# A change to a kernel

A Trainium2 kernel in raw Bass. Each change is traced through the code before it is run; then its result is given, and at the end why.

## The inputs

From the reference program:

~~~python
D_MODEL = 1024
BATCH = 1
SEQ = 512
DEPTH = 2
NSA_HEADS = 8
NSA_KV_HEADS = 2
NSA_GROUP = NSA_HEADS // NSA_KV_HEADS
HEAD_DIM = 64
ROPE_DIMS = HEAD_DIM // 4
ROPE_THETA = 500000.0
CMP_BLOCK = 32
CMP_STRIDE = 16
CMP_HIDDEN = 2 * HEAD_DIM
SLC_BLOCK = 64
SLC_TOPK = 16
WINDOW = 512
Q_BLOCK = 128
SLC_Q_CHUNK = 32
NSA_WIDTH = NSA_HEADS * HEAD_DIM
KV_WIDTH = NSA_KV_HEADS * HEAD_DIM
S5_WIDTH = 256
S5_GROUP_CH = 16
S5_GROUPS = S5_WIDTH // S5_GROUP_CH
S5_STATE = 64
N_BRANCHES = 2
N_EXPERT_GROUPS = 4
EXPERTS_PER_GROUP = 8
N_EXPERTS = N_EXPERT_GROUPS * EXPERTS_PER_GROUP
EXPERT_TOP_K = 2
EXPERT_FF = 512
MOE_BLOCK = 128
RMS_EPS = 1e-6
NEG_BIG = -1e30
IN_COLS = NSA_WIDTH + 6 * KV_WIDTH + 3 * NSA_HEADS + S5_WIDTH + N_BRANCHES * D_MODEL
kernel_name = 'hybrid_nsa_s5_hiermoe_trunk'
~~~

The reference program's inputs, by name, type and shape:

~~~text
x: float32 [1, 512, 1024]
positions: int32 [1, 512]
norm_mix: float32 [2, 1024]
norm_ffn: float32 [2, 1024]
w_in: float32 [2, 1024, 3608]
q_gain: float32 [2, 64]
k_gain: float32 [2, 64]
cmp_k_pos: float32 [2, 32, 64]
cmp_k_w1: float32 [2, 2048, 128]
cmp_k_w2: float32 [2, 128, 64]
cmp_v_pos: float32 [2, 32, 64]
cmp_v_w1: float32 [2, 2048, 128]
cmp_v_w2: float32 [2, 128, 64]
s5_a_re: float32 [2, 16, 64]
s5_a_im: float32 [2, 16, 64]
s5_log_dt: float32 [2, 16]
s5_b_re: float32 [2, 16, 64, 16]
s5_b_im: float32 [2, 16, 64, 16]
s5_c_re: float32 [2, 16, 16, 64]
s5_c_im: float32 [2, 16, 16, 64]
s5_d: float32 [2, 256]
s5_glu: float32 [2, 256, 512]
proj_nsa: float32 [2, 512, 1024]
proj_s5: float32 [2, 256, 1024]
w_out: float32 [2, 1024, 1024]
router_group: float32 [2, 1024, 4]
router_group_bias: float32 [2, 4]
router_expert: float32 [2, 1024, 32]
router_expert_bias: float32 [2, 32]
expert_gate: float32 [2, 32, 1024, 512]
expert_up: float32 [2, 32, 1024, 512]
expert_down: float32 [2, 32, 512, 1024]
~~~

## The kernel

This version passes the check below. Parts that the changes do not touch are left out, as marked.

~~~python
from contextlib import ExitStack
import itertools
import numpy as np
import concourse.bass as bass
from concourse import mybir
F32 = mybir.dt.float32
I32 = mybir.dt.int32
BF16 = mybir.dt.bfloat16
ALU = mybir.AluOpType
ACT = mybir.ActivationFunctionType
AX = mybir.AxisListType
P = 128
D = 1024
S = 512
NT = S // P
KD = D // P
DEPTH = 2
HEADS = 8
KVH = 2
GRP = HEADS // KVH
DH = 64
HALF = 8
NCMP = 31
# ... lines 24 to 28 left out
S5J = S // S5L
CH = 2 * SCH
NE = 32
# ... lines 32 to 41 left out
CW = 256
TWO_PI = 2 * np.pi
PI_1 = 6.28125
PI_2 = float(np.float32(np.float64(int((TWO_PI - PI_1) * 2 ** 21)) / 2 ** 21))
PI_3 = float(np.float32(TWO_PI - PI_1 - PI_2))
PI_MAX = 3.1415925
ROUND = 12582912.0
GATES = [0, 1, 2, 3, 8, 9, 10, 11, 12, 13, 14, 15, 4, 5, 6, 7]
CHUNKS = ([("w_in", C_Q, KD, CW), ("w_in", C_Q + CW, KD, CW), ("w_in", C_KS, KD, CW), ("w_in", C_U, KD, CW),
           ("w_in", C_KC, KD, CW)]
          + [("w_in", C_GA + CW * (g // 2), KD, CW) for g in GATES[::2]]
# ... lines 53 to 65 stand in the diff
GROUPS += [x for t in range(NT) for x in (("tq", t), ("tk", t))]
GROUPS += [("hid", 0), ("th", 0), ("cmp", 0), ("cmp", 1), ("tkc", 0)]
GIDX = {g: i for i, g in enumerate(GROUPS)}
NBANK = 3
S5B = 3
# ... lines 71 to 84 stand in the diff
FILL_LAST = 2
FILL_AT = [8] + [6] * 11 + [2, 6] * 4 + [2, 2, 6, 2]
NEAR = [(t, half) for t in range(4) for half in range(2)]
NEAR_BANK = [4, 0, 6, 2]
def fill_steps():
    at = list(itertools.accumulate(x for n in FILL_AT for x in (n, FILL_LAST)))
    ends = [e - FILL_AHEAD for e in itertools.accumulate(fill_cost(g) for g in FILL)]
    return [next((n for n, d in enumerate(at) if d >= e), len(at)) for e in ends]
FILL_STEP = fill_steps()
GATE_S5_AT = FILL_STEP[FIDX[("z", 3)]] // 2 + 1
HALF_SUMS = [(j, n, k) for j, n in PRODUCTS for k in range({1: 0, 5: 2}.get(n, 1))]
SUM_AT = {x: i + 1 for i, x in enumerate(HALF_SUMS)}
def fills_ending(step):
    return [i for i in range(FILLED, len(FILL)) if FILL_STEP[i] == step]
def product_at(j, n):
    return PRODUCTS.index((j, n))
def fast_done(j):
    return FIDX[("fast", product_at(j, 3) // 2)] + 1
def tanh_at(step):
    return [j for j in range(FAST) if FILL_STEP[fast_done(j) - 1] + 3 == step]
def sums_through(g):
    return max(i for x, i in SUM_AT.items() if x[:2] in PRODUCTS[2 * g:2 * g + 2])
# ... lines 107 to 109 left out
def head_cols(i):
    return slice((NCMP + 1) * i, (NCMP + 1) * (i + 1))
# ... lines 112 to 115 left out
def trunk(nc, a, out):
    with ExitStack() as ctx:
# ... lines 118 to 127 left out
        hT = sb("hT", [P, KD, S])
        raw = h
        mergedT = hT
        spare_slot = sb("spare_slot", [P, KD * FF])
        KB = 256
        arena = sb("arena", [P, 130 * KB])
        decay = sb("decay", [P, NST])
        def view(at_kb, *shape):
            n = int(np.prod(shape))
            v = arena[:, int(at_kb * KB):int(at_kb * KB) + n]
# ... lines 138 to 142 left out
        slots += [view(k, KD * FF) for k in (64, 80)] + [hT.rearrange("p k s -> p (k s)")]
# ... lines 144 to 146 left out
        KINDS = ("gate", "up", "down")
# ... lines 148 to 171 left out
        gates = view(32, 16, S)
        qT = view(64, GRP, S)
        kT = view(72, 2, S)
        w_last = view(64, KD, CW + 24)
        k2 = view(76, 2, KVH, S // 2)
        w1 = view(82, 2, 16, P)
        prob = view(76, 2, GRP, S)
        pT = view(92, 4, S)
        oT = view(100, GRP, S)
# ... lines 181 to 188 left out
        vcs = view(126, 2, P)
        kcT = view(127, KVH, NCMP + 1)
# ... lines 191 to 195 left out
        us5 = view(110, NST, S5J)
        sT = view(110, 2, S)
        rot_c, rot_s = (view(114 + 4 * i, NST, S5J) for i in range(2))
        zval, zsig = (view(114 + 4 * i, 2, S) for i in range(2))
        gT = view(122, 2, S)
        sq = view(122, D)
        spare = spare_slot
        w_glu = spare[:, D:2 * D].rearrange("p (k n) -> p k n", k=2)
        bbt = spare[:, 2 * D:2 * D + 512].rearrange("p (i t c) -> p i t c", i=4, t=NST)
        sbm = spare[:, 2 * D + 512:2 * D + 768].rearrange("p (i t c) -> p i t c", i=2, t=NST)
        toep = spare[:, 0:D].rearrange("p (t i c) -> p t i c", t=NST, i=S5L)
# ... lines 207 to 212 stand in the diff
        xT = view(96, 2, KD, P)
        rt = view(104.25, 8, NE)
        lg = view(105.25, NT, NR)
        row_root = view(106, NT, NROOT)
        junk = view(112, 512)
        slot_hot = view(107, 2, 2, P)
        pair_hot = view(109, 2, 2, P)
        ident = sb("ident", [P, P])
        causal = h[:, 0, 0:P]
        before = h[:, 2, 0:P]
        before_h = sb("before_h", [P, P], BF16)
# ... lines 224 to 272 left out
        halves = sb("halves", [P, 2, NT])
        slot_root = halves[:, 0, 0:1]
        MAXR = S // CAP
        x_rows = nc.dram_tensor("x_rows", (S, D + NROOT), F32, kind="Internal").ap()
        y_rows = nc.dram_tensor("y_rows", (2 * S, D), F32, kind="Internal").ap()
        cnt = sb("cnt", [P, 13])
        rounds = sb("rounds", [P, 2], I32)
        bank = ctx.enter_context(nc.psum_tensor("bank", [P, 8, 512], F32))
# ... lines 281 to 301 left out
        for n in ("sums", "mean", "root", "h", "tr", "hT"):
# ... lines 303 to 305 left out
        pj_done = sem("pj_done")
# ... lines 307 to 317 left out
        states_ready = sem("states_ready")
# ... lines 319 to 321 left out
        fill_done = sem("fill_done")
        fill_evac = sem("fill_evac")
        half_sum = sem("half_sum")
        w_sums = sem("w_sums")
        h_sums = sem("h_sums")
        gate_ready = sem("gate_ready")
# ... lines 328 to 335 left out
        kv_zero = sem("kv_zero")
# ... lines 337 to 384 left out
        y_ready = sem("y_ready", "exp")
        y_out = sem("y_out", "exp")
        half_done = sem("half_done", "exp")
        comb_step = sem("comb_step", "exp")
        y_tok = [sem(f"y_tok{i}", "exp") for i in range(NT)]
        act_chain = sem("act_chain")
        dve_chain = sem("dve_chain")
        N_POOL = 21
        N_IDENT = 9
        EMPTY = 4096
        N_ROUTE_IN = 16 * 6
        N_MIX_IN = 16 * (4 + 2 + 2 + 1)
        N_DVE_CONST = 5
        def last_use(c):
            if c < 3:
                return pj_done, GIDX[("tok", c + 2, NT - 1)] + 1
            if c < 5:
# ... lines 402 to 407 stand in the diff
        LOW, HIGH = slice(0, KD // 2), slice(KD // 2, KD)
        EARLY, LATE = slice(0, S // 2), slice(S // 2, S)
        def fast_weights(j):
            w, (s1, s2, s4) = fast_w[j % 2], fast_s[j % 2]
            one, two = slice(0, P), slice(P, 2 * P)
            return dict(a11=w[:, LOW, one], a12=w[:, HIGH, one], a21=w[:, LOW, two], a22=w[:, HIGH, two],
                        s1=s1, s2=s2, s3=w[:, LOW, two], s4=s4)
# ... lines 415 to 421 stand in the diff
            return GATES[2 * (PLAIN + j)]
        HALVES = (EARLY, LATE)
        def product(j, n):
            i = product_at(j, n)
            return fast_p[i // 2 % 2][:, HALVES[i % 2]]
        class Chain:
            def __init__(self, eng, s):
                self.eng, self.s, self.n = eng, s, 0
            def __call__(self, ins):
                ins.then_inc(self.s, 1)
                self.n += 1
# ... lines 433 to 452 left out
        def ring_count(c):
            return sum(16 * HEADS if CHUNKS[i][0] == "proj_nsa" else 16 for i in range(c + 1) if RING_AT[i] == RING_AT[c])
        block = ctx.enter_context(nc.Block())
        @block.gpsimd
        def _(pool):
# ... lines 458 to 480 left out
            step(pool.memset(ones_h[:, :], 1.0))
            step(pool.memset(qstat[:, :, :], 1.0))
            pool.wait_ge(pool_const, n[0])
            step(pool.tensor_copy(ident_h[:, :], ident[:, :]))
            step(pool.tensor_copy(causal_h[:, :], causal[:, :]))
            step(pool.tensor_copy(cmpmask_h[:, :, :], cmpmask[:, :, :]))
            step(pool.tensor_copy(before_h[:, :], before[:, :]))
            step(pool.tensor_copy(iota_f[:, :], iota_i))
            step(pool.tensor_copy(row_f[:, :, :], row_i))
            assert n[0] == N_POOL
            pool.sem_inc(mix_clear, 1)
# ... lines 492 to 500 stand in the diff
                    m = fast_gates(j)
                    first, second = gates[:, m, :], gates[:, m + 1, :]
                    i = product_at(j, n)
                    p = product(j, n)
                    pool.wait_ge(fill_evac, FIDX[("fast", i // 2)] + 1)
                    if n in (7, 3):
                        pool.wait_ge(half_sum, SUM_AT[j, {7: 6, 3: 5}[n], 0])
                    elif n in (4, 5):
                        pool.wait_ge(half_sum, SUM_AT[j, 7, 0])
                    if n == 6:
                        r = add(first[:, LATE], product(j, 1), p)
                    elif n == 2:
                        r = add(first[:, EARLY], product(j, 1), p)
                    elif n == 7:
                        r = add(second[:, LATE], first[:, LATE], p)
                    elif n == 4:
                        r = add(second[:, EARLY], second[:, LATE], p)
                    elif n == 5:
                        add(first[:, LATE], first[:, LATE], p).then_inc(half_sum, 1)
                        r = add(second[:, LATE], second[:, LATE], p)
                    else:
                        r = add(first[:, LATE], first[:, LATE], p)
                    r.then_inc(half_sum, 1)
                def group_sums(g):
                    for j, n in PRODUCTS[2 * g:2 * g + 2]:
                        if n != 1:
                            half_sums(j, n)
                def weight_sum(j, n):
                    w = fast_weights(j)
                    if n == 1:
                        c = C_FAST + j
                        pool.wait_ge(ring_in[RING_AT[c]], ring_count(c))
                    if n in (2, 4):
                        pool.wait_ge(w_sums, 4 * j + n - 1)
                    if n == 4:
                        pool.wait_ge(w_sums, 4 * j + 2)
# ... lines 537 to 546 stand in the diff
                            weight_sum(j + 1, (6, 7, 5, 3).index(n) + 1)
                def gather(idx):
                    pool.indirect_dma_start(xrow, None, x_rows[:, :], bass.IndirectOffsetOnAxis(ap=idx, axis=0),
                                            bounds_check=S - 1, oob_is_err=False).then_inc(rows_in, 16)
                def scatter(idx):
                    pool.indirect_dma_start(y_rows[:, :], bass.IndirectOffsetOnAxis(ap=idx, axis=0), yslot, None,
                                            bounds_check=2 * S - 1, oob_is_err=False).then_inc(y_out, 16)
                pool.wait_ge(table_ready, 1)
                pool.wait_ge(x_out, 32 * NT)
                gather(table[:, 1, 0:1])
                pool.wait_ge(xg_ready, 4)
                gather(table[:, 1, 1:2])
# ... lines 559 to 589 left out
        def _(sp):
            sp.dma_start(x[:, 0, :], a["x"][0][0:P, :]).then_inc(x_tile[0], 16)
            with sp.Fori(0, DEPTH) as l:
                def small(s, dst, src):
                    sp.dma_start(dst, src, allow_slow_non_contiguous=True).then_inc(s, 16)
                def weights(c):
# ... lines 596 to 598 left out
                    dst = ring[RING_AT[c]].rearrange("p (k n) -> p k n", k=k)
                    if name == "proj_nsa":
                        src = lay(name, l)[:, col:col + n].rearrange("(j g d) n -> j d g n", j=KVH, g=GRP)
                        for j in range(KVH):
                            for g in range(GRP):
                                sp.dma_start(dst[DH * j:DH * j + DH, g, :], src[j, :, g, :]).then_inc(ring_in[RING_AT[c]], 16)
                    else:
                        src = lay(name, l)[:, col:col + n].rearrange("(k p) n -> p k n", p=P)
                        sp.dma_start(dst, src).then_inc(ring_in[RING_AT[c]], 16)
# ... lines 608 to 658 left out
                def freed(i):
                    return {"gate": gate_free, "up": up_free}[KINDS[i % 6 // 2]]
                sp.wait_ge(o_evac, 8)
                for c in range(2):
                    cols = slice(512 * c, 512 * c + 512)
# ... lines 664 to 710 left out
        def _(pe):
            def chunk(c):
                pe.wait_ge(ring_in[RING_AT[c]], ring_count(c))
                return ring[RING_AT[c]].rearrange("p (k n) -> p k n", k=CHUNKS[c][2])
            def turn(t):
                pe.wait_ge(norm["mix", "h"], t + 1)
                for q in range(2):
                    i = 2 * t + q
                    if i >= 4:
                        pe.wait_ge(norm["mix", "hT"], i - 3)
# ... lines 721 to 724 left out
            def mm(dst, pairs, tap=None):
                for i, (w, m) in enumerate(pairs):
                    r = pe.matmul(dst, w, m, start=(i == 0), stop=(i == len(pairs) - 1))
                    if tap is not None and i >= len(pairs) - 4:
                        s5_step(("s5k", tap + i - (len(pairs) - 4)))
                return r
            filled = [0, 0]
            def fast_product(j, n, k):
                if n == 1 and k == 0:
                    chunk(C_FAST + j)
                elif n == 6 and k == 0:
# ... lines 736 to 751 stand in the diff
                    kind, m = FILL[i]
                    if k == 0 and i:
                        pe.wait_ge(fill_evac, i)
                    if kind == "fast":
                        r = fast_product(*PRODUCTS[2 * m + k // (KD // 2)], k % (KD // 2))
                        each = 1
                    else:
                        if kind == "gate":
                            w = chunk(5 + GATES.index(m) // 2)
                            lhs, rhs, n = w[:, k, P * (m % 2):P * (m % 2) + P], hT[:, k, :], KD
                        else:
                            pe.wait_ge(gelu_done, 2)
                            lhs, rhs, n = w_glu[:, k, P * m:P * m + P], gT[:, k, :], 2
                        r = pe.matmul(bank[:, FB, :], lhs, rhs, start=(k == 0), stop=(k == n - 1))
                        each = 2
                    last = (k + 1) * each == fill_cost(FILL[i])
                    if last:
                        r.then_inc(fill_done, 1)
                    filled[:] = [i + 1, 0] if last else [i, k + 1]
                    cost -= each
            def group(g, tap=None):
                i = GIDX[g]
# ... lines 774 to 777 left out
                if kind == "tok" and g[1] == 2:
                    pe.wait_ge(norm["mix", "hT"], 2 * g[2] + 2)
                if kind == "u":
                    w = chunk(3)
                    r = mm(b, [(w[:, k, P * g[1]:P * g[1] + P], hT[:, k, :]) for k in range(KD)])
                elif kind in ("kc", "vc"):
                    w = chunk(4)
                    o = P * (kind == "vc")
                    r = mm(b, [(w[:, k, o:o + P], hT[:, k, :]) for k in range(KD)], tap)
                elif kind == "tok" and g[1] == 5:
                    pe.wait_ge(last_in, 16)
                    r = mm(b[:, 0:CW + 24], [(hT[:, k, P * g[2]:P * g[2] + P], w_last[:, k, :]) for k in range(KD)])
                elif kind == "tok":
                    w = chunk(g[1] - 2)
                    r = mm(b[:, 0:CW], [(hT[:, k, P * g[2]:P * g[2] + P], w[:, k, :]) for k in range(KD)], tap)
                elif kind == "hid":
# ... lines 794 to 801 left out
                    for m in range(CSTR):
# ... lines 803 to 806 left out
                        if m == CSTR - 1:
                            r.then_inc(pj_done, 1)
                        fill(2)
                    return
                elif kind == "th":
                    pe.wait_ge(pj_evac, GIDX[("hid", 0)] + 1)
                    r = pe.transpose(b[:, 0:P], ghid[:, :], ident[:, :])
                elif kind == "cmp":
                    pe.wait_ge(pj_evac, GIDX[("th", 0)] + 1)
# ... lines 816 to 824 left out
                elif kind == "tq":
# ... lines 826 to 829 left out
                elif kind == "tk":
                    t = g[1]
                    for k in range(2):
                        o = 512 + 256 * k
                        r = pe.transpose(b[:, P * k:P * k + P], raw[:, t, o:o + P], ident[:, :])
                elif kind == "tkc":
                    pe.wait_ge(kcn_ready, 1)
                    r = pe.transpose(b[:, 0:NCMP], kcn[0:NCMP, :], ident[0:NCMP, 0:NCMP])
                r.then_inc(pj_done, 1)
            def s5_step(g):
# ... lines 840 to 847 left out
                elif kind == "s5l":
# ... lines 849 to 856 left out
                elif kind == "s5k":
# ... lines 858 to 866 left out
                elif kind == "s5v":
                    pe.wait_ge(s5_mat, 6)
                    pe.wait_ge(taps_ready, 10)
                    pe.wait_ge(pj_evac, GIDX[("u", 1)] + 1)
# ... lines 871 to 877 left out
                else:
                    pe.wait_ge(states_ready, 2)
                    for k, i in [(s // S5L, s % S5L) for s in range(g[1], g[2])]:
                        cols = slice(S5J * i, S5J * i + S5J)
# ... lines 882 to 892 left out
            def scores(n):
                qt, gp, br = UNITS[n]
                nk = NCMP if br == CMPB else P * (qt + 1)
                if br == CMPB:
                    if n:
                        pe.wait_ge(exp_done, 4 * (n - 1) + 1)
                    for g in range(2):
                        pe.matmul(bank[:, 0, 64 * g:64 * g + 64], qT[:, 2 * gp + g, P * qt:P * qt + P],
                                  kcT.rearrange("p j c -> p (j c)"), start=(g == 0), stop=False)
# ... lines 902 to 905 left out
                for i in range(4):
                    g, j = 2 * gp + i // 2, i % 2
                    pe.wait_ge(exp_done, 4 * n if UNITS[n - 1][2] == CMPB and i == 0 else 4 * (n - 1) + i + 1)
                    rows = slice(DH * j, DH * j + DH)
# ... lines 910 to 913 left out
            def values(n):
# ... lines 915 to 927 left out
                def add_tile(kt):
                    c = c0 + kt
                    pe.wait_ge(evac_dve if kt % 2 else evac_act, copied(n, kt))
                    if br == CMPB:
                        for g in range(2):
                            r = pe.matmul(bank[:, 6, P * g:P * g + P], vcs[:, g, :], pT[:, c % 4, 0:P], start=(g == 0), stop=False)
                    else:
                        for j in range(KVH):
                            v = raw[:, kt, 640 + 256 * (br - 1) + DH * j:640 + 256 * (br - 1) + DH * j + DH]
# ... lines 937 to 994 left out
            def prefix(t):
                pe.wait_ge(member_ready, t + 1)
                dst = bank[:, 6 + t % 2, 64:64 + NE]
                for i in range(t):
                    pe.matmul(dst, ones_h[:, :], member[:, i, :], start=(i == 0), stop=False)
                r = pe.matmul(dst, before_h[:, :], member[:, t, :], start=(t == 0), stop=True)
# ... lines 1001 to 1047 left out
            def experts(l):
# ... lines 1049 to 1057 left out
                def both(dst, moving, first, cols, n, half=None, second_half=None):
                    for k in range(n) if half is None else range(n // 2 * half, n // 2 * half + n // 2):
                        if k == n // 2 and second_half is not None:
                            wait_reg(pe, xg_ready, second_half)
                        for e in range(2):
                            w = slot_of(first + e)[:, k, cols] if half is None else half_of(first + half)[:, e, k % (n // 2), cols]
                            r = pe.matmul(dst[CAP * e:CAP * e + CAP, :], moving[:, k, CAP * e:CAP * e + CAP], w,
                                          start=(k == 0), stop=(k == n - 1))
                    return r
                def pair(pp, base, last):
# ... lines 1068 to 1072 left out
                    def matrix(dst, first, free, second_half=None):
                        if by_halves(first, last):
                            for half in range(2):
                                landed(first + half)
                                both(dst, xg, first, slice(0, FF), KD, half, second_half).then_inc(free, 1)
                        else:
                            landed(first, first + 1)
                            both(dst, xg, first, slice(0, FF), KD, None, second_half).then_inc(free, 2)
# ... lines 1081 to 1099 left out
                    for rows in range(2) if last else (None,):
                        landed(*((6 * pp + 4, 6 * pp + 5) if rows is None else (6 * pp + 4 + rows,)))
                        for half in range(2):
                            if rows != 1:
                                wait_reg(pe, y_ready, it * 2 + (1 + half))
                            r = both(bank[:, 4 + half, :], actT, 6 * pp + 4, slice(512 * half, 512 * half + 512), KF, rows)
                            if half == 0 and rows != 0:
# ... lines 1107 to 1119 left out
                for t, half in NEAR:
                    by_products = l == DEPTH - 1 and t == NT - 1
                    if t == 0:
                        wait_reg(pe, y_ready, earlier * 2 + (2 * PAIRS + 1 + half))
                    r = pe.matmul(bank[:, NEAR_BANK[t] + half, :], shareT[:, t, :], yslot[:, 512 * half:512 * half + 512],
                                  start=True, stop=not by_products)
                    if by_products:
                        pe.wait_ge(y_tok[t], 16)
                        pe.wait_ge(diag_ready, 2)
                        for k in range(2):
                            r = pe.matmul(bank[:, NEAR_BANK[t] + half, :], diag[:, k, :],
                                          ytok[t][:, k, 512 * half:512 * half + 512], start=False, stop=(k == 1))
                    r.then_inc(y_near, 1)
                    if l + 1 < DEPTH and (t, half) == NEAR[-2]:
# ... lines 1134 to 1142 left out
            for l in range(DEPTH):
# ... lines 1144 to 1147 left out
                group(("tok", 2, 0))
                turn(1)
                group(("tok", 3, 0))
                pe.wait_ge(x_tile[NT - 1], 16 * (l + 1))
                group(("tok", 4, 0))
                turn(2)
                group(("tok", 5, 0))
                turn(3)
                for c in range(2, 6):
                    group(("tok", c, 1))
                pe.wait_ge(norm["mix", "hT"], 2 * NT)
# ... lines 1159 to 1161 left out
                for c in range(2, 6):
                    group(("tok", c, 2))
# ... lines 1164 to 1166 left out
                group(("tok", 2, 3), tap=4)
                for c in range(3, 6):
                    group(("tok", c, 3))
                s5_step(("s5v", 0))
                for t in range(NT):
                    group(("tq", t))
                    group(("tk", t))
# ... lines 1174 to 1183 left out
                assert filled == [FILLED, 0]
# ... lines 1185 to 1192 left out
                fill(2 * KD * len(FILL))
# ... lines 1194 to 1202 left out
        def _(act):
# ... lines 1204 to 1212 left out
            def ffn_square(t, c):
                act.wait_ge(x_mixed, 2 * t + c + 1)
                act.activation(junk, x[:, t, 512 * c:512 * c + 512], ACT.Square, accum_out=halves[:, c, t:t + 1])\
                   .then_inc(norm["ffn", "sums"], 1)
            def ffn_norm(t):
                ffn_square(t, 0)
                for c in range(2 if t < NT - 1 else 1):
# ... lines 1220 to 1222 left out
                    act.activation(xT[:, t % 2, 4 * c:4 * c + 4, :].rearrange("p k t -> p (k t)"), bank[:, 4 + c, :], ACT.Copy)\
# ... lines 1224 to 1231 left out
            def evac(g):
                i = GIDX[g]
                act.wait_ge(pj_done, i + 1)
                b = bank[:, i % NBANK, :]
                kind = g[0]
                if kind == "u":
                    for j in range(4):
                        for i in range(S5L):
                            r = act.activation(us5[CH * (S5L - 1 - i):CH * (S5L - i), 4 * g[1] + j, :],
                                               b[CH * j:CH * j + CH, i:S:S5L], ACT.Copy)
                elif kind in ("kc", "vc"):
                    o = 1 if kind == "vc" else 0
                    for hh in range(KVH):
                        rows = slice(DH * hh, DH * hh + DH)
                        for e in range(2):
                            r = act.activation(k2[DH * e:DH * e + DH, o, hh, :], b[rows, e:S:2], ACT.Copy)
                elif kind == "tok":
                    if g[1] == 5:
                        act.activation(gsig[:, g[2], :], b[:, CW:CW + 24], ACT.Copy).then_inc(ng_copied, 1)
                    r = act.activation(raw[:, g[2], CW * (g[1] - 2):CW * (g[1] - 1)], b[:, 0:CW], ACT.Copy)
                elif kind == "hid":
                    r = act.activation(ghid[:, :], b[:, 0:P], ACT.Gelu_apprx_tanh)
                elif kind == "th":
                    r = act.activation(gcmp.rearrange("p c n -> p (c n)"), b[:, 0:P], ACT.Copy)
                elif kind == "cmp":
                    if g[1] == 0:
                        r = act.activation(kcraw[0:NCMP, :], b[0:NCMP, 0:P], ACT.Copy)
                    else:
                        act.wait_ge(kv_zero, 2)
                        for i in range(4):
                            o = DH * (i % 2)
                            r = act.activation(vcs[head_cols(i), i // 2, o:o + DH][0:NCMP], b[head_cols(i), 0:DH][0:NCMP], ACT.Copy)
                elif kind == "tq":
                    r = act.activation(qT[:, :, P * g[1]:P * g[1] + P], b.rearrange("p (g t) -> p g t", g=GRP), ACT.Copy,
                                       scale=-SCALE)
                elif kind == "tk":
                    r = act.activation(kT[:, :, P * g[1]:P * g[1] + P],
                                       b[:, 0:2 * P].rearrange("p (g t) -> p g t", g=2), ACT.Copy)
                elif kind == "tkc":
                    for hh in range(KVH):
                        rows = slice(DH * hh, DH * hh + DH)
                        r = act.activation(kcT[rows, hh, 0:NCMP], b[rows, 0:NCMP], ACT.Copy)
                r.then_inc(pj_evac, 1)
            def qk_roots(t):
                cols = slice(16 * t, 16 * t + 16) if t < NT else slice(64, 66)
                act.wait_ge(qk_mean, t + 1)
                act.activation(qstat[:, 2, cols], qstat[:, 1, cols], ACT.Sqrt).then_inc(qk_root, 1)
            def evac_fill(i):
                kind, m = FILL[i]
                act.wait_ge(fill_done, i + 1)
# ... lines 1282 to 1288 stand in the diff
                    r = act.activation(zval[:, m, :], bank[:, FB, :], ACT.Copy, scale=0.5)
                else:
                    r = act.activation(zsig[:, m - 2, :], bank[:, FB, :], ACT.Tanh, scale=0.5)
                r.then_inc(fill_evac, 1)
            def tanh_fast(j):
                act.wait_ge(half_sum, SUM_AT[j, 3, 0])
                for k in range(2):
                    g = gates[:, fast_gates(j) + k, :]
                    act.activation(g, g, ACT.Tanh, scale=0.5).then_inc(gate_ready, 1)
            def evac_fills(step):
                for i in fills_ending(step):
                    evac_fill(i)
# ... lines 1301 to 1322 left out
            def evac_prob(n, kt):
# ... lines 1324 to 1328 left out
                act.activation(pT[:, c % 4, 0:w], bank[:, 4, 0:w], ACT.Copy).then_inc(evac_act, 1)
            def evac_heads(n):
                qt, gp, br = UNITS[n]
                act.wait_ge(pv_done, first_tr(n + 1))
                act.activation(oT[:, 2 * gp:2 * gp + 2, P * qt:P * qt + P],
                               bank[:, 6, 0:2 * P].rearrange("p (g t) -> p g t", g=2), ACT.Copy)\
# ... lines 1335 to 1341 left out
            act.dma_start(pos_i[0:NCMP, NT:NT + 1],
                          a["positions"][0, CBLK - 1:S].rearrange("(c o) -> c o", o=1)[0:(NCMP - 1) * CSTR + 1:CSTR, :],
                          allow_slow_non_contiguous=True).then_inc(x_in, 16)
            for l in range(DEPTH):
# ... lines 1346 to 1371 left out
                evac(("u", 1))
                qk_roots(1)
                for g in TOKS[2] + [("kc", 0), ("vc", 0)] + TOKS[3]:
                    evac(g)
                qk_roots(2)
                evac_fill(0)
                qk_roots(3)
                act.wait_ge(ng_copied, NT)
                act.activation(gsig.rearrange("p t n -> p (t n)"), gsig.rearrange("p t n -> p (t n)"), ACT.Tanh, scale=0.5)\
                   .then_inc(gsig_ready, 1)
                evac_fill(1)
# ... lines 1383 to 1399 stand in the diff
                for i in range(4):
                    exp(0, i)
                for n in range(len(UNITS)):
                    evac_fills(2 * n)
                    evac_prob(n, 0)
                    evac_fills(2 * n + 1)
                    for i in range(4):
                        if n + 1 < len(UNITS):
                            exp(n + 1, i)
                        if i == 1 and key_tiles(UNITS[n]) > 2:
                            evac_prob(n, 2)
# ... lines 1411 to 1426 left out
                with act.Fori(0, nb * PAIRS) as it:
# ... lines 1428 to 1430 left out
                    act.activation(actT.rearrange("p a b -> p (a b)"), bank[:, 6, :], ACT.Copy).then_inc(at_ready, 1)
                    wait_reg(act, half_done, it + 1)
                    wait_reg(act, yslot_free, it + 1)
                    act.activation(yslot[:, 0:512], bank[:, 4, :], ACT.Copy).then_inc(y_ready, 1)
                    wait_reg(act, down_free, it + 1)
                    act.activation(yslot[:, 512:1024], bank[:, 5, :], ACT.Copy).then_inc(y_ready, 1)
                leave(act, left_exp)
        @block.vector
        def _(dve):
# ... lines 1440 to 1446 left out
            def reduce_angle(link, src, k, sin_in, cos_in, last):
                link.do(TS(k, src, 1.0 / TWO_PI, ROUND, ALU.mult, ALU.add))
                link.do(TS(k, k, ROUND, None, ALU.subtract))
# ... lines 1450 to 1454 left out
                link.do(TT(cos_in, cos_in, k, ALU.subtract))
# ... lines 1456 to 1481 left out
            def scale_tile(t):
                col = slice(t, t + 1)
# ... lines 1484 to 1488 left out
            def copy_turned(t):
                if t == 0:
                    dve.wait_ge(gain_in, 16)
                for i in range(2 * t, 2 * t + 2):
                    q = i % 2
                    dve.wait_ge(norm["mix", "tr"], i + 1)
                    TT(hT[:, 4 * q:4 * q + 4, P * t:P * t + P], bank[:, 4 + i % 4, :].rearrange("p (k t) -> p k t", k=4),
                       bc(g_mix[:, 4 * q:4 * q + 4], P), ALU.mult).then_inc(norm["mix", "hT"], 1)
            for l in range(DEPTH):
# ... lines 1498 to 1523 left out
                do(TS(v(T2), pr[:, :, 1], 1.0, None, ALU.subtract))
# ... lines 1525 to 1530 left out
                do(TT(v(T0), v(T0), v(T1), ALU.subtract))
# ... lines 1532 to 1534 left out
                for i, op in ((0, ALU.subtract), (1, ALU.add)):
                    for g in range(2):
                        rows = slice(DH * g, DH * g + DH)
# ... lines 1538 to 1542 left out
                def complex_product(dst_re, dst_im, a_re, a_im, b_re, b_im, tmp):
# ... lines 1544 to 1548 left out
                    r = TT(dst_re, tmp[0], tmp[1], ALU.subtract)
# ... lines 1550 to 1552 left out
                do(TT(pr[:, :, 2], v(T0), v(T1), ALU.subtract))
# ... lines 1554 to 1571 left out
                def sums_qk(t):
                    if t < NT:
                        rows, cols, width, src = slice(0, P), slice(16 * t, 16 * t + 16), D, raw[:, t, :]
                        dve.wait_ge(pj_evac, GIDX[("tok", 5, t)] + 1)
                    else:
                        rows, cols, width, src = slice(0, NCMP), slice(64, 66), P, kcraw[0:NCMP, :]
                        dve.wait_ge(pj_evac, GIDX[("cmp", 0)] + 1)
# ... lines 1579 to 1584 left out
                def turned(x, rows, col, slot):
                    n = int(np.prod(x.shape[1:-1]))
                    x1, x2 = x[..., 0:HALF], x[..., HALF:2 * HALF]
# ... lines 1588 to 1590 left out
                    c, s = (y.broadcast_to(list(x1.shape)) for y in tab)
# ... lines 1592 to 1594 left out
                    return x1, x2, c, s, tmp
                def rope(parts, rows, col):
                    parts = [turned(x, rows, col, slot) for x, slot in parts]
                    for x1, x2, c, s, tmp in parts:
                        for i, (u, w) in enumerate(((x1, c), (x2, s), (x2, c), (x1, s))):
                            link(TT(tmp[i], u, w, ALU.mult))
                    link.sync()
                    for x1, x2, c, s, tmp in parts:
                        link(TT(x1, tmp[0], tmp[1], ALU.subtract))
                        link(TT(x2, tmp[2], tmp[3], ALU.add))
                    link.sync()
                def norm_qk(t):
                    r = qstat[:, 0, 16 * t:16 * t + 16]
                    Q = qn[t].rearrange("p (g d) -> p g d", d=DH)
                    K = raw[:, t, 512:1024].rearrange("p (b g d) -> p b g d", b=2, d=DH)[:, :, 0:2, :]
                    rk = r[:, 8:16].rearrange("p (b g) -> p b g", b=2)[:, :, 0:2].unsqueeze(3).broadcast_to([P, 2, 2, DH])
                    for j in range(KVH):
                        link(TT(Q.rearrange("p (g j) d -> p g j d", j=KVH)[:, :, j, :],
                                raw[:, t, 256 * j:256 * j + 256].rearrange("p (g d) -> p g d", d=DH),
# ... lines 1614 to 1617 left out
                    rope([(Q, 0), (K, 8)], slice(0, P), t)
# ... lines 1619 to 1631 left out
                for i, (x1, x2) in enumerate(((pr, pi), (pn, pr))):
                    link(TT(wide[0], c_re, bc(x1[:, :, 1:5], CH), ALU.mult))
                    do(TT(wide[1], c_im, bc(x2[:, :, 1:5], CH), ALU.mult))
# ... lines 1635 to 1654 left out
                def place_taps():
                    dve.wait_ge(taps_done, 1)
                    for i in range(S5L):
                        for b in range(i, S5L):
                            d = b - i
                            dst = toep[CH * (S5L - 1 - i):CH * (S5L - i), :, b, :]
                            src = bank[CH * d:CH * d + CH, S5B, 0:NST * CH].rearrange("p (t c) -> p t c", t=NST)
                            r = TT(dst, src, dmat[0:CH], ALU.add) if d == 0 else dve.tensor_copy(dst, src)
# ... lines 1663 to 1683 left out
                def chunk_scan():
# ... lines 1685 to 1693 left out
                    do(TT(w[2], w[2], w[3], ALU.subtract))
                    for t in range(NST):
                        dec = decay[:, t:t + 1].broadcast_to([P, S5J])
                        for i in range(2):
                            link(dve.tensor_tensor_scan(s5w[2 * i + 1][:, t, :], dec, s5w[2 * i][:, t, :], 0.0,
                                                        ALU.mult, ALU.add))
                    link.sync()
                    link(dve.memset(s5x[:, :, :, 0:1], 0.0))
                    link(TT(w[0], w[1], rc, ALU.mult))
                    link(TT(w[2], w[3], rs_, ALU.mult))
                    link.sync()
                    n = S5J - 1
                    TT(s5x[:, 0, :, 1:S5J], s5w[0][:, :, 0:n], s5w[2][:, :, 0:n], ALU.subtract).then_inc(states_ready, 1)
                    dve.wait_ge(states_ready, 1)
# ... lines 1708 to 1726 stand in the diff
                        w, c = w1[:, i, m, :], cpos[:, i, m:m + 1]
                        if m:
                            dve.wait_ge(cpos_ready, 2 * (m - 1) + i + 1)
                            r = STT(hid_pos[:, i, :], w, c, hid_pos[:, i, :], ALU.mult, ALU.add)
                        else:
                            r = TS(hid_pos[:, i, :], w, c, None, ALU.mult)
# ... lines 1733 to 1740 stand in the diff
                do(TT(K3, K3, mid(k_gain[0:NCMP, :], 2), ALU.mult))
                rope([(K3, 0)], slice(0, NCMP), NT)
                dve.sem_inc(kcn_ready, 1)
                dve.wait_ge(gsig_ready, 1)
                do(TS(gsig, gsig, 1.0, 0.5, ALU.add, ALU.mult))
                def gate_s5():
                    dve.wait_ge(fill_evac, FIDX[("z", 3)] + 1)
                    for m in range(2):
                        STT(sT[:, m, :], zsig[:, m, :], 1.0, zval[:, m, :], ALU.add, ALU.mult).then_inc(sT_ready, 1)
                def maximum(n, i):
                    qt, gp, br = UNITS[n]
# ... lines 1752 to 1785 left out
                for i in range(4):
                    maximum(0, i)
                for n in range(len(UNITS)):
                    weigh(n)
                    for i in range(4):
                        if n + 1 < len(UNITS):
                            maximum(n + 1, i)
                        if i % 2 and key_tiles(UNITS[n]) > i:
                            evac_prob(n, i)
                    if n == GATE_S5_AT:
                        gate_s5()
# ... lines 1797 to 1803 stand in the diff
                    TT(mergedT[:, m, :], gates[:, m, :], gates[:, 8 + m, :], ALU.add).then_inc(merged, 1)
                V = lambda i: rs[:, i, :]
                FIRST, RANK, ROUND_, PAIR, B_, A_, H64, T0_, T1_ = range(9)
                def mix_in_x(t, c):
                    dve.wait_ge(out_mm, 2 * t + c + 1)
                    xv = x[:, t, 512 * c:512 * c + 512]
                    STT(xv, bank[:, c, :], 0.5, xv, ALU.mult, ALU.add).then_inc(x_mixed, 1)
                def rstd(t):
                    dve.wait_ge(norm["ffn", "sums"], 2 * t + 2)
                    do(TT(stat[:, 1, t:t + 1], halves[:, 0, t:t + 1], halves[:, 1, t:t + 1], ALU.add))
                    TS(stat[:, 1, t:t + 1], stat[:, 1, t:t + 1], 1.0 / D, EPS, ALU.mult, ALU.add).then_inc(norm["ffn", "mean"], 1)
# ... lines 1815 to 1817 left out
                def choose(t):
# ... lines 1819 to 1827 left out
                    do(TS(rt[:, 0, 0:4], desc[:, 0:4], rs[:, 1, t:t + 1], 1.0, ALU.is_equal, ALU.subtract))
# ... lines 1829 to 1842 left out
                def assign(t):
# ... lines 1844 to 1851 left out
                    pair = link(TS(pl(PAIR), pl(T0_), ROUND, None, ALU.subtract))
# ... lines 1853 to 1865 left out
                    do(TS(pl(ROUND_), pl(T1_), ROUND, None, ALU.subtract))
# ... lines 1867 to 1902 left out
                for t in range(NT):
                    link(TS(lg[:, t, 0:4], lg[:, t, 0:4], rs[:, 0, t:t + 1], None, ALU.subtract))
                link.sync()
                dve.sem_inc(r_exp_in, 1)
                do(TT(V(6), V(3), V(2), ALU.subtract))
# ... lines 1908 to 1917 left out
                do(TT(w_far[:, :, :], wk, w_near[:, :, :], ALU.subtract))
# ... lines 1919 to 1945 left out
                for t in range(NT):
                    for k, dst in enumerate((share, share_b)):
                        late(TS(dst[:, t, :], iota_f[:, :], place[:, B_, t, k:k + 1], w_near[:, t, k:k + 1],
# ... lines 1949 to 2021 left out
~~~

## The check

Each version is built for the chip and then run in the instruction-level simulator with its race detector on. The run must end, and the outputs must be finite and agree with the reference within bounds. A version can fail by a data race, a semaphore race, a deadlock, NaN or inf, wrong values, a read of memory that it has not written, or a refusal by the build. The simulator fills memory that was never written with NaN and refuses most reads of bytes that still belong to an earlier tile. The race detector takes semaphore waits and drains, with what follows from them, as order. Queue order serves between TensorE's matmuls and transposes, except in the row-tile case below; on another engine it does not order a compute instruction's write after an earlier compute instruction's read, whatever the distance. It also counts as data races, when nothing orders them, two engines on one PSUM bank and 32-partition quadrant, reads included; two matmuls from different row tiles of one tiling mode into one bank and quadrant; and two Pool instructions in which different Q7 cores both read or both write the same 16 partitions, the cores being counted from each operand's start partition. A wait on an engine's compute instruction covers its earlier compute instructions. Most reads of SBUF or PSUM bytes last written under another tensor's name are refused, padding included.

## Change 1, to the kernel above

~~~diff
--- before.py
+++ after.py
@@ -53,13 +53,11 @@
           + [("proj_s5", 0, 2, D), ("proj_nsa", 0, 4, 512), ("proj_nsa", 512, 4, 512)])
 NRING = 4
 KEEP = (4, 3, 6)
-PLAIN = 2
+PLAIN = 1
 FAST = 8 - PLAIN
 C_FAST = 5 + PLAIN
-RING_AT = [0, 1, 2] + [3, 3] + [3, 2] + [0, 2] * (FAST // 2) + [1, 0, 2]
+RING_AT = [0, 1, 2] + [3, 3] + [3] + [0, 2] * (FAST // 2) + [0] + [2, 3, 0]
 def chunk_before(c):
-    if c == C_FAST + FAST:
-        return c - 2
     return max((i for i in range(c) if RING_AT[i] == RING_AT[c]), default=None)
 TOKS = [[("tok", c, t) for c in range(2, 6)] for t in range(NT)]
 GROUPS = TOKS[0] + TOKS[1] + [("u", 0), ("u", 1)] + TOKS[2] + [("kc", 0), ("vc", 0)] + TOKS[3]
@@ -71,14 +69,14 @@
 FB = 7
 ORDER = (1, 2, 6, 7, 4, 5, 3)
 PRODUCTS = [(j, n) for j in range(FAST) for n in ORDER]
-FILL = [("gate", i) for i in GATES[:2 * PLAIN]] + [("fast", g) for g in range(14)]
+FILL = [("gate", i) for i in GATES[:2 * PLAIN]] + [("fast", g) for g in range(18)]
 for m in range(4):
-    FILL += [("z", m), ("fast", 14 + m)]
-FILL += [("fast", g) for g in range(18, len(PRODUCTS) // 2)]
+    FILL += [("z", m), ("fast", 18 + m)]
+FILL += [("fast", g) for g in range(22, (len(PRODUCTS) + 1) // 2)]
 FIDX = {g: i for i, g in enumerate(FILL)}
 def fill_cost(g):
-    return 2 * KD if g[0] == "gate" else 4 if g[0] == "z" else KD
-FILLED = 2 * PLAIN + 2
+    return 2 * KD if g[0] == "gate" else 4 if g[0] == "z" else KD // 2 * len(PRODUCTS[2 * g[1]:2 * g[1] + 2])
+FILLED = 2 * PLAIN + 6
 FILL_AHEAD = sum(fill_cost(g) for g in FILL[:FILLED])
 CMPB, SLC, WIN = range(3)
 UNITS = [(qt, gp, br) for qt in range(NT) for gp in range(GRP // 2) for br in range(3)]
@@ -207,6 +205,8 @@
         cT = spare[:, 2 * D + 768:2 * D + 1280].rearrange("p (i k n) -> p i k n", i=2, k=2)
         dmat = spare[:, 2 * D + 1280:2 * D + 1536].rearrange("p (t c) -> p t c", t=NST)
         rtmp = spare[:, 2 * D:2 * D + 384].rearrange("p (i g d) -> p i g d", i=4, g=12)
+        tok_t2 = arena[:, 14 * KB:46 * KB].rearrange("p (a x) -> p a x", a=2)[:, :, 0:2 * KB]
+        tok_t2 = tok_t2.rearrange("p a (k s) -> p a k s", k=2)
         fast_p = [spare[:, 2432 + S * i:2432 + S * i + S] for i in range(2)]
         gsig = spare[:, 3840:3840 + 24 * NT].rearrange("p (t n) -> p t n", t=NT)
         w_o = view(64, 2, KD, 512)
@@ -402,6 +402,8 @@
                 return pj_done, GIDX[[("u", 1), ("vc", 0)][c - 3]] + 1
             if c < C_FAST:
                 return fill_done, FIDX[("gate", GATES[2 * (c - 5) + 1])] + 1
+            if c == C_FAST + FAST + 1:
+                return fill_done, FIDX[("fast", product_at(FAST - 1, 6) // 2)] + 1
             if c < C_FAST + FAST:
                 return fill_done, fast_done(c - C_FAST)
             return merge_mm, KD // 2 if c == 14 else KD
@@ -415,7 +417,7 @@
         def fast_tokens():
             t4 = raw[:, :, 512:1024].rearrange("p t (b x d) -> p t b x d", b=2, x=2)[:, :, :, 0, :]
             return dict(b11=hT[:, LOW, EARLY], b12=hT[:, LOW, LATE], b21=hT[:, HIGH, EARLY], b22=hT[:, HIGH, LATE],
-                        t1=raw[:, :, 0:256], t2=raw[:, :, 256:512], t3=hT[:, LOW, LATE], t4=t4)
+                        t1=raw[:, :, 0:256], t2=tok_t2, t3=hT[:, LOW, LATE], t4=t4)
         FACTORS = {1: ("a11", "b11"), 6: ("s2", "t2"), 2: ("a12", "b21"), 7: ("s3", "t3"), 5: ("s1", "t1"),
                    4: ("a22", "t4"), 3: ("s4", "b22")}
         def fast_gates(j):
@@ -492,9 +494,6 @@
             pool.sem_inc(exp_clear, 1)
             with pool.Fori(0, DEPTH) as l:
                 pool.memset(ones, 1.0).then_inc(ones_ready, 1)
-                pool.wait_ge(pj_done, GIDX[("tk", NT - 1)] + 1)
-                for y in (vcs, kcT):
-                    pool.memset(y, 0.0).then_inc(kv_zero, 1)
                 def add(out_, x1, x2):
                     return pool.tensor_tensor(out=out_, in0=x1, in1=x2, op=ALU.add)
                 def half_sums(j, n):
@@ -537,10 +536,28 @@
                     out_, x1, x2, op = {1: ("s1", "a21", "a22", ALU.add), 2: ("s2", "s1", "a11", ALU.subtract),
                                         3: ("s3", "a11", "a21", ALU.subtract), 4: ("s4", "a12", "s2", ALU.subtract)}[n]
                     pool.tensor_tensor(out=w[out_], in0=w[x1], in1=w[x2], op=op).then_inc(w_sums, 1)
+                pool.wait_ge(pj_done, GIDX[("tok", 5, NT - 1)] + 1)
                 for n in range(1, 5):
                     weight_sum(0, n)
-                pool.wait_ge(states_ready, 2)
-                for g in range(len(PRODUCTS) // 2):
+                b = fast_tokens()
+                halves = lambda y: y.rearrange("p (a k) s -> p a k s", a=2)
+                pool.wait_ge(fill_done, 2 * PLAIN)
+                pool.tensor_tensor(out=b["t3"], in0=b["b22"], in1=b["b12"], op=ALU.subtract).then_inc(h_sums, 1)
+                pool.wait_ge(h_sums, 1)
+                pool.tensor_tensor(out=tok_t2, in0=halves(b["t3"]), in1=halves(b["b11"]), op=ALU.add).then_inc(h_sums, 1)
+                pool.wait_ge(pj_done, GIDX[("tk", NT - 1)] + 1)
+                pool.wait_ge(h_sums, 2)
+                for i in range(2):
+                    two = slice(2 * i, 2 * i + 2)
+                    blocks = lambda y: y.rearrange("p k (b d) -> p k b d", b=2)
+                    pool.tensor_tensor(out=b["t4"][:, two], in0=blocks(b["b21"][:, two]), in1=blocks(tok_t2[:, i]),
+                                       op=ALU.subtract).then_inc(h_sums, 1)
+                pool.tensor_tensor(out=halves(b["t1"]), in0=halves(b["b22"]), in1=tok_t2, op=ALU.subtract).then_inc(h_sums, 1)
+                for y in (vcs, kcT):
+                    pool.memset(y, 0.0).then_inc(kv_zero, 1)
+                for g in range((len(PRODUCTS) + 1) // 2):
+                    if g == 3:
+                        pool.wait_ge(states_ready, 2)
                     group_sums(g)
                     for j, n in PRODUCTS[2 * g:2 * g + 2]:
                         if n in (6, 7, 5, 3) and j + 1 < FAST:
@@ -736,16 +753,19 @@
                     pe.wait_ge(h_sums, 2)
                     pe.wait_ge(w_sums, 4 * j + 2)
                 elif n == 7 and k == 0:
+                    pe.wait_ge(w_sums, 4 * j + 3)
+                elif n == 4 and k == 0:
                     pe.wait_ge(h_sums, 4)
-                    pe.wait_ge(w_sums, 4 * j + 3)
+                elif n == 5 and k == 0:
+                    pe.wait_ge(h_sums, 5)
                 elif n == 3 and k == 0:
                     pe.wait_ge(w_sums, 4 * j + 4)
                 a, b = FACTORS[n]
                 half = product_at(j, n) % 2
-                dst, w, h = bank[:, FB, HALVES[half]], fast_weights(j)[a][:, k, :], fast_tokens()[b][:, k]
+                dst, w, h = bank[:, FB, HALVES[half]], fast_weights(j)[a][:, k, :], (tok_t2[:, k // 2, k % 2] if b == "t2" else fast_tokens()[b][:, k])
                 if n == 4:
                     dst = dst.rearrange("p (b d) -> p b d", b=2)
-                return pe.matmul(dst, w, h, start=(half == 0 and k == 0), stop=(half == 1 and k == KD // 2 - 1))
+                return pe.matmul(dst, w, h, start=(half == 0 and k == 0), stop=((half == 1 or (j, n) == PRODUCTS[-1]) and k == KD // 2 - 1))
             def fill(cost):
                 while cost > 0 and filled[0] < len(FILL):
                     i, k = filled
@@ -1282,7 +1302,8 @@
                 if kind == "fast":
                     if m >= 2:
                         act.wait_ge(half_sum, sums_through(m - 1))
-                    r = act.activation(fast_p[m % 2], bank[:, FB, :], ACT.Copy)
+                    w = S // 2 * len(PRODUCTS[2 * m:2 * m + 2])
+                    r = act.activation(fast_p[m % 2][:, 0:w], bank[:, FB, 0:w], ACT.Copy)
                 elif kind == "gate":
                     r = act.activation(gates[:, m, :], bank[:, FB, :], ACT.Tanh, scale=0.5)
                 elif m < 2:
@@ -1383,17 +1404,17 @@
                 for t in range(NT):
                     evac(("tq", t))
                     evac(("tk", t))
-                for i in range(2, 4):
+                for i in range(2, 6):
                     evac_fill(i)
                 evac(("hid", 0))
-                evac_fill(4)
+                evac_fill(6)
                 evac(("th", 0))
                 evac(("cmp", 0))
                 evac(("cmp", 1))
                 qk_roots(NT)
                 table_of(ACT.Gelu_apprx_tanh, 1)
                 act.wait_ge(states_ready, 2)
-                evac_fill(5)
+                evac_fill(7)
                 gelus(0)
                 evac(("tkc", 0))
                 gelus(1)
@@ -1708,19 +1729,6 @@
                     link(TT(w[0], w[3], rc, ALU.mult))
                     do(TT(w[2], w[1], rs_, ALU.mult))
                     TT(s5x[:, 1, :, 1:S5J], s5w[0][:, :, 0:n], s5w[2][:, :, 0:n], ALU.add).then_inc(states_ready, 1)
-                def token_sums(*which):
-                    b = fast_tokens()
-                    for n in which:
-                        if n == 3:
-                            dve.wait_ge(fill_done, 2 * PLAIN)
-                        if n in (2, 4):
-                            dve.wait_ge(h_sums, n // 2)
-                        out_, x1, x2 = {1: ("t1", "b12", "b11"), 2: ("t2", "b22", "t1"), 4: ("t4", "b21", "t2"),
-                                        3: ("t3", "b22", "b12")}[n]
-                        x1, x2 = b[x1], b[x2]
-                        if n == 4:
-                            x1, x2 = (y.rearrange("p k (b d) -> p k b d", b=2) for y in (x1, x2))
-                        TT(b[out_], x1, x2, ALU.subtract).then_inc(h_sums, 1)
                 dve.wait_ge(mix_in, N_MIX_IN)
                 for m in range(CSTR):
                     for i in range(2):
@@ -1733,8 +1741,6 @@
                         r.then_inc(cpos_ready, 1)
                 dve.wait_ge(pj_done, GIDX[("tk", NT - 1)] + 1)
                 chunk_scan()
-                token_sums(1, 2)
-                token_sums(4, 3)
                 sums_qk(NT)
                 K3 = kcn[0:NCMP, :].rearrange("p (g d) -> p g d", d=DH)
                 do(TT(K3, kcraw[0:NCMP, :].rearrange("p (g d) -> p g d", d=DH), bc(qstat[0:NCMP, 0, 64:66], DH), ALU.mult))
@@ -1797,7 +1803,7 @@
                 for m in range(KD):
                     dve.wait_ge(merge_mm, m + 1)
                     if m % 2 == 0:
-                        dve.wait_ge(gate_ready, 2 * (m // 2 + (1 if m < 4 else 3)))
+                        dve.wait_ge(gate_ready, {0: 4, 2: 6, 4: 12, 6: 14}[m])
                     o = 2 * (m % 2)
                     link(STT(gates[:, m, :], gates[:, m, :], 1.0, bank[:, o, :], ALU.add, ALU.mult))
                     do(STT(gates[:, 8 + m, :], gates[:, 8 + m, :], 1.0, bank[:, o + 1, :], ALU.add, ALU.mult))
~~~

### Trace

1. The diff, hunk by hunk.
 - PLAIN 2→1, so FAST=7 and C_FAST=6. RING_AT changes, and the special case in `chunk_before` is dropped.
 - FILL, `fill_cost` and FILLED change; the last fast group holds one product.
 - A new view `tok_t2` lies in the arena.
 - `last_use` gets a case for `C_FAST + FAST + 1`.
 - `t2` moves from `raw` to `tok_t2`.
 - Pool: kv zeroing moves later. The token sums arrive on h_sums, and states_ready is awaited only at g==3.
 - PE: h_sums waits become 2, 4, 5; a half-width last group is added.
 - ACT: a narrower last copy and more early evacuations.
 - DVE: `token_sums` is removed, and the gate_ready thresholds become a table.

2. Sizes. CHUNKS has 5+8+3=16 entries. RING_AT is [0,1,2,3,3,3,0,2,0,2,0,2,0,2,3,0], also 16. Chunks 6..12 are j=0..6, with even j in ring 0 and odd j in ring 2. Chunk 13 (`proj_s5`) goes to ring 2, 14 (`proj_nsa` first half) to ring 3, and 15 to ring 0. PRODUCTS has 49 entries, so groups run 0..24 and group 24 is (6,3) alone.

3. Fill budget. Before: 4·16+2·8=80. After: 2·16+6·8=80, with FILLED=8. Does `assert filled == [FILLED, 0]` still hold? The same cost is consumed before it and 80 ends on a group boundary, so yes. The last group costs 4, and with `each = 1`, `last` is met at k=3. The stop flag is set there through `(j, n) == PRODUCTS[-1]`. The ACT copy takes w=256, so no unwritten half of bank 7 is read.

4. gate_ready. Pairs by j start at GATES[2*(1+j)]: 2, 8, 10, 12, 14, 4, 6. m=0 needs 8,9 (j=1), count 4. m=2 needs 2,3 and 10,11 (j=2), 6. m=4 needs 4,5 and 12,13 (j=5), 12. m=6 needs 6,7 and 14,15, 14. The table {4,6,12,14} matches.

5. h_sums on Pool. t3 gives 1, t2 gives 2, the two halves of t4 give 3 and 4, and t1 gives 5. PE waits 2 at n=6 (covering t3 for n=7), 4 at n=4 and 5 at n=5. Could t3, written in place over b12, disturb earlier matmuls? `pool.wait_ge(fill_done, 2 * PLAIN)` is 2, after both plain gates; earlier `hT` readers precede them on PE, and the Trainium skill says matmuls complete in program order. Inputs t3 and t2 are awaited through h_sums 1 and 2 before Pool reads them. The t1 and t4 writes into `raw` follow `pj_done` of the last tk, which comes after the transposes and what fed them. Closed.

6. Deadlock? Pool does the zeroing before its group loop, and PE's early products from n=6 on depend on h_sums and w_sums, whose Pool work needs tk, the plain gates and the load of chunk 6. Does anything in groups 0..2 stall ahead of states_ready? Those groups wait on fill_evac, evacuated by ACT at `range(2, 6)`; DVE's `chunk_scan` needs tk, the `mix_in` loads awaited ahead of it and the left-out s5 inputs. No cycle is visible.

7. Does writing `fast_p` early hit the S5 tables? `fast_p[1]` is spare[2944:3456], over parts of `cT` (2816..3328) and `dmat` (3328..3584). `dmat` is read in `place_taps`; PE's s5v waits taps_ready 10 before the tq groups, and ACT evacuates fast 1 after them. The printed readers of `cT` are left out, so this stays open for `cT` and does not decide.

8. Where is `tok_t2`? `arena[:, 14*KB:46*KB]` split in two gives floats 14..16 KB and 30..32 KB. `gates` starts at 32. Ring slots of 2048 floats (8·256 or 4·512) are 8 KB units, so four fill 0..32 if laid in order: the halves are the tails of ring 1 and ring 3. The ring lines are left out, but the old `chunk_before(13)` returned 11, which is j=4, for ring 1. That fits the even-j sums living in ring 1 and, by symmetry, the odd-j sums in ring 3. Ring 1 gets no chunk after chunk 1, so the first half is safe. Ring 3 gets chunk 5 and then chunk 14.

9. First write of the second half: after fill_done 2, which is the end of chunk 5. Closed.

10. Last read: `tok_t2[:, k // 2, k % 2]` at k=2,3 of product (6,6). product_at(6,6)=44, so group 22.

11. What holds chunk 14 back? The printed `chunk_before(14)` is `max` over i<14 with ring 3, so 5. `last_use(5)` takes `if c < C_FAST` (5<6) and returns fill_done, FIDX[gate 1]+1 = 2. That is passed long before group 22. The old special case in `chunk_before` shows that a load waits on `last_use(chunk_before(c))`; the three lines that issue the wait are left out.

12. Does the new case supply the wait? It tests c == 14 within `last_use`, so it is reached only when 14 is the argument, that is, the chunk whose successor is being loaded. It names the end of group 22, exactly the point at which `tok_t2` is free, but `chunk_before(14)` hands over 5. With that reading the case does not guard the load of 14. It also replaces `merge_mm, KD // 2 if c == 14`.

13. Does SP queue order save it? If chunk 13 is issued first, it waits on `last_use(11)` = fast_done(5): product (5,3) is index 41, group 20. Then chunk 14 may start after group 20, while (6,6) in group 22 still reads 30..32. The DMA writes 4·512=2048 floats per partition, the whole of ring 3. Nothing printed orders it after group 22.

14. Forecast. The counts, thresholds and Pool sums close. The weak place is ring 3: the DMA of chunk 14 against PE's read of `tok_t2` at (6,6), guarded only by fill_done 2 and possibly group 20, with the added case keyed to the wrong chunk. An unordered write and read there would be reported as a data race ahead of any comparison of values. The left-out wait lines and ring layout leave some chance that the new case is what the load consults.

Verdict before the run: it fails with a data race (chance of passing: 33 in 100).

### Result

The version failed with a data race.

~~~text
RaceCondition: Single-core race (core 0)
READ(arena) without proper synchronization with prior op WRITE(arena) that updates ring_in3 to 112, but this READ only waited on ring_in3 >= 48. The prior op is SDMA packets on HWDGE queue of SP (qSPDynamicHW) engines 0,1,2,3,4,5,6,7,8,9,10,11,12,13,14,15 (#48 on engine 0).
Prior Instruction I-719 :  SP DMACopy out=[dt.float32@arena_set+7680:[[33280, 64], [1, 512]], R64[SP_bcreg0_lo:SP_bcreg0_hi]] in=[dt.float32@in_proj_nsa_set:R[SP_tmp_717][[1024, 64], [1, 512]], R64[SP_bcreg0_lo:SP_bcreg0_hi]] queue=qSPDynamicHW mode=Copy oob_is_err=True cce_op=AluOpType.bypass single_packet=False ant_dge_precooked=False  update:S[ring_in3]+=16
Current Instruction I-2789 :  PE Matmult out=[dt.float32@bank_set+3584:[[4096, 128], [1, 256]]] in=[dt.float32@arena_set+7680:[[33280, 128], [1, 256]], dt.float32@arena_set+2816:[[33280, 128], [1, 128]]] start_tensor_calc=False stop_tensor_calc=False tile_size=(128, 128) tile_position=(0, 0) 
~~~

## Trying a fix

Steps 11 to 13 found it: `arena_set+7680` is `tok_t2[:, 1, 0]`, read at (6,6) with k=2, and I-719, raising `ring_in3` to 112, is chunk 14's fourth copy. The case belongs on chunk 5, which `chunk_before(14)` names; chunk 14 keeps `merge_mm`.

~~~diff
--- before.py
+++ after.py
@@ -401,8 +401,8 @@
             if c < 5:
                 return pj_done, GIDX[[("u", 1), ("vc", 0)][c - 3]] + 1
+            if c == C_FAST - 1:
+                return fill_done, FIDX[("fast", product_at(FAST - 1, 6) // 2)] + 1
             if c < C_FAST:
                 return fill_done, FIDX[("gate", GATES[2 * (c - 5) + 1])] + 1
-            if c == C_FAST + FAST + 1:
-                return fill_done, FIDX[("fast", product_at(FAST - 1, 6) // 2)] + 1
             if c < C_FAST + FAST:
                 return fill_done, fast_done(c - C_FAST)
~~~

The load of chunk 14 now waits for group 22, which follows the last `tok_t2` read and the last odd-j product. Chunk 15 already waits for group 24, so no new cycle appears if loads go in index order. The risks are left-out lines: the S5 tables under `fast_p`, and whatever later overwrites ring 1, whose last chunk is 1 while its sums live until j=6. Chance of passing: 72 in 100.

The patched version passed the check.

The run confirms that chunk 14's load, once held until group 22 is done, no longer races with the read of `tok_t2`; the patched version was not run on a chip. This cures the fault and keeps the change, giving up only an earlier start of that load. That the reader was (6,6) and that loads wait on `last_use(chunk_before(c))` rest on left-out lines. The restored `merge_mm` release was not tested alone.

## Why change 1 failed

The deciding rule comes from the code: each load must wait for the last reader of its bytes, scratch views laid over the slot included, and not only for the last use of the weights that the slot held. Before the change `t2` lay in `raw`, outside the ring; ring 3 got no chunk after chunk 5 in a layer, and the load of chunk 13 into ring 1 had its own case in `chunk_before`, which returned chunk 11.

A chip is harmed too: the Trainium skill's overview says that engines synchronise only through semaphores, so projection weights can replace the sums.

The trace in hindsight. Steps 10 to 13 decided it, and on the load of chunk 14 they hold. Step 8 inferred the ring layout from left-out lines; the message bears out ring 3. Step 11 took the unseen load wait from the old special case, which the result and the repair bear out. Step 13's queue order, with chunk 13 before 14, rests on left-out lines and stays unproved. Step 7's doubt about `cT` is settled for this check by the patched version, which keeps those `fast_p` writes. Step 12's remark on the lost `merge_mm, KD // 2 if c == 14` has no bearing: `chunk_before` never returns 14, so no load waits on `last_use(14)`.

To carry over. When a scratch view is laid over a weight ring slot, trace the release of the next load into that slot with the argument really passed: a last-use case keyed to the loaded chunk instead of its predecessor does not guard that load.
